# Stick-breaking attention with the two heads of a pair packed across two PSUM banks, plus merged row-statistics broadcasts and updated matmul cost figures

A Trainium2 kernel in Tile, reviewed for correctness before it was run.

## The reference

~~~python
import math
import jax, jax.numpy as jnp
from jax import lax
import numpy as np
D_MODEL = 1024
BATCH = 1
SEQ = 256
DEPTH = 2
HEAD_DIM = 64
MEM_HEADS = 4
MEM_WIDTH = MEM_HEADS * HEAD_DIM
SB_HEADS = (D_MODEL - MEM_WIDTH) // (2 * HEAD_DIM)
MOBA_HEADS = SB_HEADS
SB_WIDTH = SB_HEADS * HEAD_DIM
MOBA_WIDTH = MOBA_HEADS * HEAD_DIM
MIX_WIDTH = SB_WIDTH + MOBA_WIDTH + MEM_WIDTH
IN_COLS = 4 * SB_WIDTH + 4 * MOBA_WIDTH + 2 * MEM_WIDTH
MEM_LEN = 256
SB_BLOCK = 128
MOBA_BLOCK = 256
MOBA_TOPK = 3
MOBA_Q_CHUNK = 64
ROPE_THETA = 500000.0
ROPE_DIMS = HEAD_DIM // 4
NORM_EPS = 1e-6
NEG_INF = -1e30
kernel_name = "hybrid_stickbreak_moba_memxattn"
def rms_norm(x, g):
    xf = x.astype(jnp.float32)
    y = xf * lax.rsqrt(jnp.mean(xf * xf, axis=-1, keepdims=True) + NORM_EPS)
    return (y * g.astype(jnp.float32)).astype(x.dtype)
def split_heads(t, n_heads):
    b, s, _ = t.shape
    return t.reshape(b, s, n_heads, HEAD_DIM).transpose(0, 2, 1, 3)
def merge_heads(t):
    b, h, s, d = t.shape
    return t.transpose(0, 2, 1, 3).reshape(b, s, h * d)
def partial_rotary(t, pos):
    half = ROPE_DIMS // 2
    inv_freq = jnp.float32(ROPE_THETA) ** (-jnp.arange(half, dtype=jnp.float32) * 2.0 / ROPE_DIMS)
    ang = pos.astype(jnp.float32)[:, None] * inv_freq[None, :]
    cos, sin = jnp.cos(ang), jnp.sin(ang)
    tf = t.astype(jnp.float32)
    x1, x2, rest = tf[..., :half], tf[..., half:ROPE_DIMS], tf[..., ROPE_DIMS:]
    out = jnp.concatenate([x1 * cos - x2 * sin, x2 * cos + x1 * sin, rest], axis=-1)
    return out.astype(t.dtype)
def stick_breaking_attention(q, k, v):
    T = q.shape[2]
    scale = HEAD_DIM ** -0.5
    outs = []
    for i in range(T // SB_BLOCK):
        q0, q1 = i * SB_BLOCK, (i + 1) * SB_BLOCK
        qb = q[:, :, q0:q1]
        kb, vb = k[:, :, :q1], v[:, :, :q1]
        z = jnp.einsum('bhqd,bhkd->bhqk', qb, kb, preferred_element_type=jnp.float32) * scale
        past = jnp.arange(q1)[None, :] < jnp.arange(q0, q1)[:, None]
        log_beta = jax.nn.log_sigmoid(z)
        log_one_minus = jnp.where(past, log_beta - z, 0.0)
        later = lax.cumsum(log_one_minus, axis=3, reverse=True) - log_one_minus
        w = jnp.where(past, jnp.exp(log_beta + later), 0.0)
        outs.append(jnp.einsum('bhqk,bhkd->bhqd', w.astype(v.dtype), vb))
    return jnp.concatenate(outs, axis=2)
def moba_attention(q, k, v):
    B, H, T, dh = q.shape
    n_blk = -(-T // MOBA_BLOCK)
    Tp = n_blk * MOBA_BLOCK
    pad = [(0, 0), (0, 0), (0, Tp - T), (0, 0)]
    kp, vp = jnp.pad(k, pad), jnp.pad(v, pad)
    kblk = kp.reshape(B, H, n_blk, MOBA_BLOCK, dh)
    vblk = vp.reshape(B, H, n_blk, MOBA_BLOCK, dh)
    kmean = jnp.mean(kblk.astype(jnp.float32), axis=3)
    topk = min(MOBA_TOPK, n_blk - 1)
    scale = dh ** -0.5
    bi = jnp.arange(B)[:, None, None, None]
    hi = jnp.arange(H)[None, :, None, None]
    def chunk(ci):
        c0 = ci * MOBA_Q_CHUNK
        qc = lax.dynamic_slice_in_dim(q, c0, MOBA_Q_CHUNK, axis=2)
        t_pos = c0 + jnp.arange(MOBA_Q_CHUNK)
        own = c0 // MOBA_BLOCK
        own_start = own * MOBA_BLOCK
        k_own = lax.dynamic_slice_in_dim(kp, own_start, MOBA_BLOCK, axis=2)
        v_own = lax.dynamic_slice_in_dim(vp, own_start, MOBA_BLOCK, axis=2)
        s_own = jnp.einsum('bhqd,bhkd->bhqk', qc, k_own, preferred_element_type=jnp.float32) * scale
        causal = (own_start + jnp.arange(MOBA_BLOCK))[None, :] <= t_pos[:, None]
        s_own = jnp.where(causal, s_own, NEG_INF)
        if topk > 0:
            gate = jnp.einsum('bhqd,bhnd->bhqn', qc.astype(jnp.float32), kmean)
            gate = jnp.where(jnp.arange(n_blk) < own, gate, -jnp.inf)
            _, sel = lax.top_k(gate, topk)
            sel_valid = sel < own
            k_sel = kblk[bi, hi, sel]
            v_sel = vblk[bi, hi, sel]
            s_sel = jnp.einsum('bhqd,bhqnkd->bhqnk', qc, k_sel, preferred_element_type=jnp.float32) * scale
            s_sel = jnp.where(sel_valid[..., None], s_sel, NEG_INF)
            s_sel = s_sel.reshape(B, H, MOBA_Q_CHUNK, topk * MOBA_BLOCK)
            p = jax.nn.softmax(jnp.concatenate([s_sel, s_own], axis=-1), axis=-1)
            p_sel = p[..., :topk * MOBA_BLOCK].reshape(B, H, MOBA_Q_CHUNK, topk, MOBA_BLOCK)
            p_own = p[..., topk * MOBA_BLOCK:]
            o = (jnp.einsum('bhqnk,bhqnkd->bhqd', p_sel.astype(v.dtype), v_sel)
                 + jnp.einsum('bhqk,bhkd->bhqd', p_own.astype(v.dtype), v_own))
        else:
            p_own = jax.nn.softmax(s_own, axis=-1)
            o = jnp.einsum('bhqk,bhkd->bhqd', p_own.astype(v.dtype), v_own)
        return o
    outs = lax.map(chunk, jnp.arange(T // MOBA_Q_CHUNK))
    return outs.transpose(1, 2, 0, 3, 4).reshape(B, H, T, dh)
def memory_attention(q, mk, mv):
    s = jnp.einsum('bhqd,bhmd->bhqm', q, mk, preferred_element_type=jnp.float32) * (HEAD_DIM ** -0.5)
    p = jax.nn.softmax(s, axis=-1)
    return jnp.einsum('bhqm,bhmd->bhqd', p.astype(mv.dtype), mv)
def setup_inputs(seed: int = 0) -> dict:
    key = jax.random.key(seed)
    ks = jax.random.split(key, 8)
    x = jax.random.normal(ks[0], (BATCH, SEQ, D_MODEL), jnp.float32)
    mem = jax.random.normal(ks[1], (BATCH, MEM_LEN, D_MODEL), jnp.float32)
    norm_g = 1.0 + 0.02 * jax.random.normal(ks[2], (DEPTH, D_MODEL), jnp.float32)
    w_in = jax.random.normal(ks[3], (DEPTH, D_MODEL, IN_COLS), jnp.float32) * D_MODEL ** -0.5
    mem_norm_g = 1.0 + 0.02 * jax.random.normal(ks[4], (DEPTH, D_MODEL), jnp.float32)
    w_mem_kv = jax.random.normal(ks[5], (DEPTH, D_MODEL, 2 * MEM_WIDTH), jnp.float32) * D_MODEL ** -0.5
    w_out = jax.random.normal(ks[6], (DEPTH, MIX_WIDTH, D_MODEL), jnp.float32) * MIX_WIDTH ** -0.5
    final_norm_g = 1.0 + 0.02 * jax.random.normal(ks[7], (D_MODEL,), jnp.float32)
    return {"x": x, "mem": mem, "norm_g": norm_g, "w_in": w_in, "mem_norm_g": mem_norm_g,
            "w_mem_kv": w_mem_kv, "w_out": w_out, "final_norm_g": final_norm_g}
def reference(x, mem, norm_g, w_in, mem_norm_g, w_mem_kv, w_out, final_norm_g):
    T = x.shape[1]
    pos = jnp.arange(T)
    widths = [SB_WIDTH] * 4 + [MOBA_WIDTH] * 4 + [MEM_WIDTH] * 2
    split_at = np.cumsum(widths)[:-1].tolist()
    for layer in range(DEPTH):
        h = rms_norm(x, norm_g[layer])
        proj = jnp.einsum('btd,dc->btc', h, w_in[layer])
        sb_q, sb_k, sb_v, sb_g, mb_q, mb_k, mb_v, mb_g, mem_q, mem_g = jnp.split(proj, split_at, axis=-1)
        o_sb = stick_breaking_attention(split_heads(sb_q, SB_HEADS), split_heads(sb_k, SB_HEADS),
                                        split_heads(sb_v, SB_HEADS))
        o_sb = merge_heads(o_sb) * jax.nn.silu(sb_g)
        q_mb = partial_rotary(split_heads(mb_q, MOBA_HEADS), pos)
        k_mb = partial_rotary(split_heads(mb_k, MOBA_HEADS), pos)
        o_mb = moba_attention(q_mb, k_mb, split_heads(mb_v, MOBA_HEADS))
        o_mb = merge_heads(o_mb) * jax.nn.silu(mb_g)
        m = rms_norm(mem, mem_norm_g[layer])
        mkv = jnp.einsum('bmd,dc->bmc', m, w_mem_kv[layer])
        mk, mv = jnp.split(mkv, 2, axis=-1)
        o_mem = memory_attention(split_heads(mem_q, MEM_HEADS), split_heads(mk, MEM_HEADS),
                                 split_heads(mv, MEM_HEADS))
        o_mem = merge_heads(o_mem) * jax.nn.silu(mem_g)
        mixed = jnp.concatenate([o_sb, o_mb, o_mem], axis=-1)
        x = x + jnp.einsum('btc,cd->btd', mixed, w_out[layer])
    return rms_norm(x, final_norm_g)
_drawn_inputs = setup_inputs
def setup_inputs(seed=0):
    import zlib
    import numpy as np
    out = dict(_drawn_inputs(seed))
    spreads = {}
    factors = {'norm_g': 5.072, 'mem_norm_g': 8.0, 'final_norm_g': 2.868}
    for name, (base, spread) in spreads.items():
        noise = np.random.default_rng([zlib.crc32(name.encode()), seed]).standard_normal(out[name].shape)
        drawn = base * np.exp(spread * noise) if base else spread * noise
        out[name] = __import__('jax').numpy.asarray(drawn.astype(out[name].dtype))
    for name, factor in factors.items():
        out[name] = (out[name] * factor).astype(out[name].dtype)
    return out
~~~

## The kernel before

This version passed the check below.

Parts that the change does not touch are left out, as marked.

~~~python
from contextlib import ExitStack
import concourse.bass as bass
import concourse.tile as tile
from concourse import mybir
from concourse._compat import with_exitstack
F32 = mybir.dt.float32
FR = mybir.dt.float32r
BF = mybir.dt.bfloat16
AF = mybir.ActivationFunctionType
OP = mybir.AluOpType
AX = mybir.AxisListType
PSUM = bass.MemoryType.PSUM
DEPTH = 2
D = 1024
KT = 8
SBH = 6
MEMH = 4
EPS = 1e-6
CH = 768
COLS = {"sb_qk": (0, 768), "sb_q": (0, 384), "sb_k": (384, 384), "sb_v": (768, 384), "sb_g": (1152, 384),
        "mb_q": (1536, 384), "mb_k": (1920, 384), "mb_v": (2304, 384), "mb_g": (2688, 384),
        "mem_q": (3072, 256), "mem_g": (3328, 256)}
LEAD = 7
RAW = 5
KORD = (0, 1, 2, 3, 4, 5, 6, 7)
LAT_SAME, LAT_CROSS = 130.0, 240.0
PE_LATE = 100.0
NORM_LATE = 1800.0
DG_LATE = 400.0
P_H0 = -8
P_RX = 1
P_M0 = 12
P_RM = 12
P_M1 = 4
URG = 2
X67_AT = 5
CST_AT = 9
X0_AT = 8
X1_AT = 14
DMA_GBS = 380.0
SP_ISSUE = 450.0
DMA_LAT = 2200.0
DMA_GBS_1K = 300.0
TRIP_LAT = 3500.0
MEM_AT = 1
ORDER = (["sb_qk", "mb_k", "mb_q", "mb_g", "mk", "mv", "mem_q", "sb_v", "sb_g", "mb_v", "mem_g"],
         ["mk", "mv", "mb_g", "mb_q", "mb_k", "mem_q", "sb_k", "sb_g", "sb_q", "mem_g", "sb_v", "mb_v"])
GATES = {"sb_g": ((0, 1, 2),), "mb_g": ((0, 1, 2),), "mem_g": ((0,), (1,))}
HOLD = 12000.0
HALVES = [("F", 0, "mem", 0), ("F", 0, "mem", 1), ("F", 1, "mem", 0)]
CROWD = 2
SPARE1 = 3
SPARE2 = 2
DVE_HI = 400.0
SLACK_PE = 60.0
SLACK = 120.0
# ... lines 57 to 70 left out
class Sched:
    def __init__(self):
# ... lines 73 to 75 left out
        self.cur = None
    def spawn(self, gen, prio, t=0.0):
        k = Task(gen, prio)
        k.t = k.t0 = t
# ... lines 80 to 93 left out
    def mark(self, name):
        self.ready[name] = self.cur.t + LAT_CROSS
    def free(self, tag, buf):
        self.res[tag].items.append((self.cur.t + LAT_CROSS, None, buf))
    def _avail(self, k, eng):
# ... lines 99 to 139 left out
    def run(self):
        while self.tasks:
# ... lines 142 to 154 left out
            assert cands, [(k.gen.__name__, k.req) for k in self.tasks]
            s0, _, eng0, _ = min(cands, key=lambda c: (c[0], c[1]))
            slack = SLACK_PE if eng0 == "pe" else SLACK
            cands = [c for c in cands if c[2] == eng0 and c[0] <= s0 + slack]
            if eng0 == "pe":
                cands = self._by_form(cands)
            _, _, eng, k = min(cands, key=lambda c: (c[1], c[0]))
            if eng == "pe":
                self.form = k.req.get("form", "full")
                self.held.pop(k, None)
            t = self._avail(k, eng)
            bufs = []
            for tag in k.req.get("alloc", ()):
                b = self.res[tag].best()
                self.res[tag].items.remove(b)
                bufs.append(b[2])
            k.t0 = t
            self._step(k, (eng, bufs))
@with_exitstack
def hybrid_trunk(ctx: ExitStack, tc: tile.TileContext, x, mem, norm_g, w_in, w_mem_kv, w_out,
                 final_norm_g, xT, memT, gcols, consts, out):
    nc = tc.nc
    cpool = ctx.enter_context(tc.tile_pool(name="const", bufs=1))
    ppool = ctx.enter_context(tc.tile_pool(name="psum", bufs=1, space=PSUM))
    ctx.enter_context(tc.manual_schedule())
    S = Sched()
    nc.scalar.preload_act_table_set("natural_log_exp_and_others")
    def is_psum(ap):
        return ap.tensor.name.startswith("bank")
    mode = {"m": None}
    def pe_mode(m, dt=None):
        full = (128, 128)
        if mode["m"] in (m, None):
            c = 0.0
        elif mode["m"] == full:
            c = 145.0
        else:
            c = 110.0 if dt == BF else 205.0
        mode["m"] = m
        return c
    def mm(out, lhsT, rhs, start, stop, **kw):
        n = _free(rhs)
        half = lhsT.shape[0] == 64 or out.shape[0] == 64
        if lhsT.dtype == FR:
            c = max(60.0, n * 0.4167 + 13.0)
        elif lhsT.dtype == BF:
            c = max(28.0, n * 0.44)
        else:
            c = max(110.0, n * 1.667 + 10.0)
        nc.tensor.matmul(out, lhsT=lhsT, rhs=rhs, start=start, stop=stop, **kw)
        m = (lhsT.shape[0], out.shape[0])
        S.op("pe", (0.5 * c if half else c) + pe_mode(m, lhsT.dtype))
    def tr(out, in_, idt):
        nc.tensor.transpose(out, in_, idt)
        S.op("pe", 109.0 + pe_mode((128, 128)))
    def act(out, in_, func=AF.Copy, **kw):
        c = 0.833 * _free(in_) + (50.0 if is_psum(in_) else 93.0)
        for a in ("scale", "bias"):
            if a in kw and not isinstance(kw[a], float):
                c += 93.0
        if "accum_out" in kw:
            c += 93.0
        if func == AF.Copy and not kw:
            nc.scalar.copy(out, in_)
        else:
            nc.scalar.activation(out, in_, func, **kw)
        S.op("act", c)
    def tt(out, a, b, op):
        nc.vector.tensor_tensor(out, a, b, op=op)
        S.op("dve", 1.0417 * _free(out) + 69.0)
    def stt(out, a, s, b, op0, op1):
        nc.vector.scalar_tensor_tensor(out, a, s, b, op0=op0, op1=op1)
        S.op("dve", 1.0417 * _free(out) + (69.0 if isinstance(s, float) else 130.0))
    def ts(out, a, s, op=OP.mult):
        nc.vector.tensor_scalar(out, a, s, None, op0=op)
        S.op("dve", 1.0417 * _free(out) + 65.0)
    def copy(out, in_, eng):
        if eng == "act":
            act(out, in_)
# ... lines 234 to 236 left out
    def R(*eng, **kw):
        kw["eng"] = [e if isinstance(e, tuple) else (e, 0.0) for e in eng]
        return kw
    def sb(name, shape, dt=F32):
        return cpool.tile(shape, dt, name=name)
    xs = sb("xs", [128, 2, D])
    cst = sb("cst", [128, 512])
    gc = sb("gc", [128, 32])
    smask = sb("smask", [128, 128])
    cmask = sb("cmask", [128, 256])
    negT = sb("negT", [128, 128], FR)
    negone = sb("negone", [128, 128], FR)
    junk = sb("junk", [128, 512], BF)
    gb = sb("gb", [128, D])
    uT = sb("uT", [128, KT, 256])
    Tb = [sb(f"T{i}", [128, KT, 512], FR) for i in range(2)]
    Ts = [(T[:, :, 0:256], T[:, :, 256:512], T) for T in Tb]
    mxhi = sb("mxhi", [128, KT, 256], FR)
    mxlo = sb("mxlo", [128, KT, 256], FR)
    qs = {n: sb(n + "_q", [128, c, 256]) for n, c in (("sb", 3), ("mem", 2))}
    ks = {n: sb(n + "_k", [128, c, 256]) for n, c in (("sb", 3), ("mem", 2))}
    qs["mb"], ks["mb"] = uT[:, 0:3, :], uT[:, 3:6, :]
    vv = {n: sb(n, [128, 2, h, d]) for n, h, d in (("sb_v", 6, 64), ("mb_v", 6, 64), ("mv", 4, 64))}
    gT = sb("gT", [128, KT, 256])
    S.res["ev"] = Res([sb(f"ev{i}", [128, 256]) for i in range(3)])
    raws = [sb(f"raw{i}", [128, CH]) for i in range(RAW)]
    both = [sb(f"hl{i}", [128, 2, CH], FR) for i in range(LEAD)]
    his, los = [b[:, 0, :] for b in both], [b[:, 1, :] for b in both]
    S.res["bank"] = Res([ppool.tile([128, 512], F32, name=f"bank{i}") for i in range(8)])
    S.res["a"] = Res([sb(f"a{i}", [128, 384]) for i in range(3)])
    S.res["w"] = Res([sb(f"w{i}", [128, 512]) for i in range(4)])
    S.res["ah"] = Res([(sb(f"ah{i}", [128, 384], FR), sb(f"al{i}", [128, 384], FR)) for i in range(2)])
    S.res["wT"] = Res([sb(f"wT{i}", [128, 384]) for i in range(5)])
    S.res["D"] = Res([sb(f"D{i}", [128, 1024]) for i in range(2)])
    S.res["F0"], S.res["F1"] = Res([]), Res([])
    dpool = ctx.enter_context(tc.tile_pool(name="turn", bufs=1, space=bass.MemoryType.DRAM))
    S.res["Z"] = Res([dpool.tile([128, 1024], F32, name=f"Z{i}") for i in range(3)])
    S.res["ga"] = Res([sb(f"ga{i}", [128, 768]) for i in range(2)])
    S.res["rn"] = Res([(sb(f"rn{i}", [128, 384]), sb(f"ru{i}", [128, 96])) for i in range(2)])
    S.res["st"] = Res([sb(f"st{i}", [128, 4]) for i in range(8)])
    dg = sb("dg", [128, 2, 128], FR)
    rcx = sb("rcx", [128, 4])
    rcm = sb("rcm", [128, 4])
    rbx = sb("rbx", [128, 256])
    rbm = sb("rbm", [128, 256])
    ss = {(l, t): sb(f"ss{l}{t}", [128, 8]) for l in range(DEPTH + 2) for t in range(2)}
    ident = cst[:, 0:128]
    cosr = cst[:, 128:320].rearrange("p (t h d) -> p t h d", t=2, h=6)
    nsin = cst[:, 320:416].rearrange("p (t h d) -> p t h d", t=2, h=6)
    psin = cst[:, 416:512].rearrange("p (t h d) -> p t h d", t=2, h=6)
    dma_t = {"t": 500.0}
    def queue(nbytes, run, now):
        dma_t["t"] = max(dma_t["t"], now) + nbytes / (DMA_GBS if run > 1024 else DMA_GBS_1K)
        return dma_t["t"] + DMA_LAT
    def dma(dst, src, name=None, q=None, now=0.0):
        (q or nc.sync).dma_start(dst, src)
        if q is None:
            S.T["sp"] = max(S.T["sp"], now) + SP_ISSUE
        t = queue(_free(dst) * 4 * dst.shape[0], dst.shape[-1] * 4, now)
        if name:
            S.ready[name] = t
    class Piece:
        def __init__(self, name, layer, src, width):
            self.name, self.layer, self.width, self.src = name, layer, width, src
            self.nk = CH // width
            self.kord = KORD if name[:2] == "wo" else tuple(range(KT))
            self.kmap = {}
        def loc(self, k, col):
            c, j, o = [e for e in self.kmap[k] if e[0] <= col][-1]
            return j, o + col - c
    order = []
    for l in range(DEPTH):
# ... lines 309 to 426 left out
    def tr_k(p, X, c, acc, k):
# ... lines 428 to 430 left out
        if last:
            mm(acc[:, 256:512], lo[:, o:o + 128], X[0][:, k, :], False, False)
        mm(acc, hi[:, o:o + 128], X[2][:, k, :], k == 0, last)
        if not last:
            mm(acc[:, 256:512], lo[:, o:o + 128], X[0][:, k, :], False, False)
    def wneed(p, k, col=0):
        j = p.loc(k, col)[0]
        prog["cur"] = max(prog["cur"], j)
        return [("hi", j), ("lo", j)]
    def release(p, k):
        for _, j, _ in p.kmap[k]:
            if chunks[j][1][-1] == k:
                S.mark(("free", j))
    def nat_unit(p, X, t, acc, xneed, i0=0, i1=KT, seeded=False):
        for i in range(i0, i1):
            k = p.kord[i]
            yield R("pe", need=wneed(p, k) + xneed(k) + ["seeded"] * (seeded and i == 0))
            nat_k(p, X, t, acc, k, i == 0 and not seeded, i == KT - 1)
            if t == 1:
                release(p, k)
    def tr_unit(p, X, c, acc, xneed, last):
        for k in range(KT):
            yield R("pe", need=wneed(p, k, c * 128) + xneed(k))
            tr_k(p, X, c, acc, k)
            if last:
                release(p, k)
    def stat_block(src, sst, i, n):
        act(junk[:, :src.shape[-1]], src, AF.Square, scale=1.0 / 32, accum_out=sst[:, i:i + 1])
        if i < n - 1:
            yield R("dve")
            nc.vector.tensor_scalar(sst[:, 4 + i:5 + i], sst[:, i:i + 1], 1.0,
                                    sst[:, 3 + i:4 + i] if i else EPS, op0=OP.mult, op1=OP.add)
            S.op("dve", 75.0)
    def rstd(sst, n, r):
        yield R("act")
        act(r, sst[:, n - 1:n], AF.Ln, bias=sst[:, 2 + n:3 + n])
        yield R("act")
        act(r, r, AF.Exp, scale=-0.5)
    def row_stats(l, t, src, key, rc, rb):
        for i in range(2):
            yield R("act", need=[(key, t)])
            yield from stat_block(src[:, i * 512:(i + 1) * 512], ss[l, t], i, 2)
        if key == "mem":
            if t == 0:
                dma(gb, mem_r[:, 1, :], ("mem", 1), now=S.cur.t)
            else:
                bcast_row(norm_g[1], ("gb", 0))
        yield from rstd(ss[l, t], 2, rc[:, t:t + 1])
        yield R("dve", need=["cst"])
        ts(dg[:, 0, :], ident, rc[:, t:t + 1])
        yield R("dve")
        stt(dg[:, 1, :], ident, rc[:, t:t + 1], dg[:, 0, :].bitcast(F32), OP.mult, OP.subtract)
        _, (pt,) = yield R("pe", alloc=["bank"], need=["setup0"], late=DG_LATE)
        mm(pt[:, :128], negone, dg[:, 0, :], True, False)
        mm(pt[:, :128], negone, dg[:, 1, :], False, True)
        yield R("dve")
        ts(rb[:, t * 128:(t + 1) * 128], pt[:, :128], -1.0)
        S.free("bank", pt)
        yield R("dve")
        ts(rc[:, 2 + t:3 + t], rc[:, t:t + 1], 0.125)
        S.mark((key, "rows", t))
    def rows_done(key, name):
        yield R("dve", need=[(key, "rows", 0), (key, "rows", 1)])
        S.mark(name)
    def rows_task(l, src, key, name, rc, rb):
        for t in range(2):
            yield from row_stats(l, t, src(t), key, rc, rb)
        S.mark(name)
    def norm_task(l, t, H, done):
        src = xs[:, t, :]
        r = ss[l, t][:, 7:8]
        yield from rstd(ss[l, t], 3, r)
        for q in range(2):
            s = slice(q * 512, (q + 1) * 512)
            _, (w,) = yield R("dve", need=[("gb", 0)], alloc=["w"])
            stt(w, src[:, s], r, gb[:, s], OP.mult, OP.mult)
            _, (pt,) = yield R("pe", alloc=["bank"], late=NORM_LATE)
            for i in range(4):
                tr(pt[:, i * 128:(i + 1) * 128], w[:, i * 128:(i + 1) * 128], ident)
            S.free("w", w)
            pv = pt.rearrange("p (k c) -> p k c", k=4)
            o_hi = H[0][:, q * 4:q * 4 + 4, t * 128:(t + 1) * 128]
            o_lo = H[1][:, q * 4:q * 4 + 4, t * 128:(t + 1) * 128]
            yield R("act")
            act(o_hi, pv)
            yield R("dve")
            tt(o_lo, pv, o_hi.bitcast(F32), OP.subtract)
            S.free("bank", pt)
            S.mark(done + (q,))
        S.mark(done)
# ... lines 521 to 525 left out
    def scale_lo(src, need, col, H, done):
        for k in range(KT):
            yield R("dve", need=[done + ("hi", k)] + [("hi", 0)] * (k == 0))
            stt(H[1][:, k, :], src[:, k, :], gc[:, col + k:col + k + 1], H[0][:, k, :].bitcast(F32),
                OP.mult, OP.subtract)
            S.mark(done + (k,))
    def scale_task(src, need, col, H, done, prio):
        S.spawn(scale_hi(src, need, col, H, done), prio, S.cur.t)
        S.spawn(scale_lo(src, need, col, H, done), prio, S.cur.t)
    def load_memT(l):
        for q in range(4):
            dma(uT[:, q * 2:q * 2 + 2, :], memT_r[:, q * 2:q * 2 + 2, :], ("memT", l, 2 * q), now=S.cur.t)
            S.ready["memT", l, 2 * q + 1] = S.ready["memT", l, 2 * q]
    wTs, scs, sps, ws, Fs, ropes = {}, {}, {}, {}, {}, {}
    turn, place = {"sb": 0, "w": 0}, {}
    HCOL = {"sb": 0, "mb": 384, "mem": 768}
    VN = {"sb": "sb_v", "mb": "mb_v", "mem": "mv"}
    def move(out, src, scale=1.0):
        fast = 0.52 if not is_psum(src) else 1.04
        e, _ = yield R(("act", 0.833 * _free(src)), ("dve", fast * _free(src)))
        if e == "act":
            if isinstance(scale, float) and scale == 1.0:
                act(out, src)
            else:
                act(out, src, AF.Copy, scale=scale)
        elif isinstance(scale, float) and scale == 1.0:
            copy(out, src, "dve")
        else:
            ts(out, src, scale)
    def pair_scores(l, kind, c):
        qn, kn = {"sb": ("sb_q", "sb_k"), "mem": ("mem_q", "mk"), "mb": ("mb_q", "mb_k")}[kind]
        _, sc = yield R("pe", need=["setup", (qn, l, c), (kn, l, c)], alloc=["bank", "bank"],
                      spare=SPARE1, spare2=SPARE2, form="row")
        if kind == "mem":
            regs = [(slice(0, 256), slice(0, 128), slice(0, 256)), (slice(256, 512), slice(128, 256), slice(0, 256))]
        elif kind == "sb":
            regs = [(slice(0, 256), slice(0, 128), slice(0, 256)), (slice(256, 384), slice(128, 256), slice(128, 256))]
        else:
            regs = [(slice(0, 128), slice(0, 128), slice(0, 128)), (slice(128, 384), slice(128, 256), slice(0, 256))]
        st, mv_ = (ks[kind], qs[kind]) if kind == "sb" else (qs[kind], ks[kind])
        for j, (o, a, b) in enumerate(regs):
            for h in range(2):
                r = slice(h * 64, h * 64 + 64)
                out, rhs = sc[h][:, o], mv_[r, c, b]
                if kind == "mb":
                    rhs = mv_.rearrange("p c x -> p (c x)").rearrange("p (i t c a) -> p c t i a", i=4, t=2, c=3)[r, c, 0:1 + j]
                    out = out.rearrange("p (t i a) -> p t i a", i=4, a=32)
                mm(out, st[r, c, a], rhs, j == 0, j == 1)
        if kind != "sb":
            place[l, kind, c] = len(place)
        for h in range(2):
            S.mark(("qkdone", l, kind, 2 * c + h))
            scs[l, kind, 2 * c + h] = sc[h]
    def sb_head(l, h):
        yield R("dve", need=[("qkdone", l, "sb", h)])
        zb = scs.pop((l, "sb", h))
        z = zb[:, :384]
        zd = zb.rearrange("p (j c) -> p j c", c=256)[:, :, 0:128]
        tt(zd, zd, smask.unsqueeze(1).broadcast_to([128, 2, 128]), OP.add)
        _, (a,) = yield R("act", alloc=["a"])
        act(a, z, AF.Abs)
        yield R("act")
        act(a, a, AF.Exp, scale=-1.0)
        yield R("act")
        act(a, a, AF.Ln, bias=1.0)
        yield R("dve")
        stt(a, z, 0.0, a, OP.max, OP.add)
        e, (hl,) = yield R(("act", 320.0), ("dve", 200.0), alloc=["ah"], cond=lambda: 3 * l + h // 2 <= turn["sb"])
        copy(hl[0], a, e)
        yield R("dve")
        tt(hl[1], a, hl[0].bitcast(F32), OP.subtract)
        S.free("a", a)
        S.mark(("sp", l, h))
        sps[l, h] = (z, hl)
        yield R("act", need=[("sums", l, h // 2)])
        _, (wT,) = yield R("act", alloc=["wT"])
        act(wT[:, :384], z, AF.Exp)
        S.free("bank", zb)
        S.ready["wT", l, "sb", h] = S.cur.t + LAT_CROSS
        wTs[l, "sb", h] = wT
    def pair_sums(l, c):
        yield R("pe", need=[("sp", l, 2 * c), ("sp", l, 2 * c + 1)])
        zs = [sps.pop((l, 2 * c + b)) for b in range(2)]
        for z, hl in zs:
            for x in hl:
                mm(z[:, 0:384], negT, x, False, False, skip_group_check=True)
        for z, hl in zs:
            for i, x in enumerate(hl):
                mm(z[:, 128:256], negone, x[:, 256:384], False, i == 1, skip_group_check=True)
            S.free("ah", hl)
        turn["sb"] += 1
        S.mark(("sums", l, c))
    def soft_head(l, h, kind):
        mb = kind == "mb"
        reg = [(0, 128), (128, 384)] if mb else [(0, 256), (256, 512)]
        if mb:
            _, (st, w) = yield R("dve", alloc=["st", "w"], need=[("qkdone", l, kind, h)],
                                 cond=lambda: place[l, kind, h // 2] <= turn["w"] + 1)
            sc = scs.pop((l, kind, h))
            for t, (r0, r1) in enumerate(reg):
                nc.vector.tensor_tensor_reduce(w[:, r0:r1], sc[:, r0:r1], cmask[:, 256 - r1 + r0:256], -1.0, 3.0e38,
                                               OP.add, OP.min, st[:, t:t + 1])
                S.op("dve", 1.0417 * (r1 - r0) + 69.0)
                if t == 0:
                    yield R("dve")
            S.free("bank", sc)
            yield R("act")
            for t, (r0, r1) in enumerate(reg):
                act(w[:, r0:r1], w[:, r0:r1], AF.Exp, scale=-1.0, bias=st[:, t:t + 1], accum_out=st[:, 2 + t:3 + t])
        else:
            _, (st,) = yield R("dve", alloc=["st"], need=[("qkdone", l, kind, h)])
            sc = scs.pop((l, kind, h))
            for t, (r0, r1) in enumerate(reg):
                nc.vector.tensor_reduce(st[:, t:t + 1], sc[:, r0:r1], axis=AX.X, op=OP.max, negate=True)
                S.op("dve", 1.0417 * (r1 - r0) + 65.0)
                if t == 0:
                    yield R("dve")
            _, (w,) = yield R("act", alloc=["w"], cond=lambda: place[l, kind, h // 2] <= turn["w"] + 1)
            for t, (r0, r1) in enumerate(reg):
                act(w[:, r0:r1], sc[:, r0:r1], AF.Exp, bias=st[:, t:t + 1], accum_out=st[:, 2 + t:3 + t])
            S.free("bank", sc)
        yield R("dve")
        nc.vector.reciprocal(st[:, 0:2], st[:, 2:4])
        S.op("dve", 81.0)
        yield R("dve")
        for t, (r0, r1) in enumerate(reg):
            ts(w[:, r0:r1], w[:, r0:r1], st[:, t:t + 1])
        S.free("st", st)
        S.mark(("w", l, kind, h))
        ws[l, kind, h] = w
    def pair_turn(l, kind, c):
        n = 3 if kind == "mb" else 4
        e = 64 * n
        D = None
        for b in range(2):
            h = 2 * c + b
            _, bufs = yield R("dve", need=[("w", l, kind, h)], alloc=[] if b else ["D"])
            D = D or bufs[0]
            w = ws.pop((l, kind, h))
            o = D[:, :4 * e].rearrange("p (j m r) -> p m j r", j=4, r=32)[:, b * n:(b + 1) * n]
            nc.vector.transpose(o, w[:, :n * 128].rearrange("p (m j r) -> p m j r", j=4, r=32))
            S.op("dve", 1.0417 * n * 128 + 65.0)
            S.free("w", w)
        turn["w"] += 1
        F = yield from trip(D, None, e, ("F", l, kind, c), alloc=["F%d" % l])
        Fs[l, kind, c] = F
    def pair_task(l, kind, c):
        vn = VN[kind]
        V = vv[vn]
        k = HCOL[kind] // 128 + c
        if kind == "sb":
            need = [("wT", l, kind, 2 * c), ("wT", l, kind, 2 * c + 1)]
        else:
            need = [("F", l, kind, c)]
        _, (o,) = yield R("pe", alloc=["bank"], spare=1, form="col", crowd=1 if kind == "mem" and c == 1 else CROWD,
                          need=need + [(vn, l)])
        n = 3 if kind == "mb" else 4
        if kind == "sb":
            w2 = [wTs.pop((l, kind, 2 * c + b)) for b in range(2)]
        else:
            F = Fs.pop((l, kind, c))
            Fb = F[:, :256 * n].rearrange("p (i m a) -> p m i a", i=4, a=32)
        for j in range(2):
            q0 = 0 if j == 0 or kind == "mem" else 128
            for b in range(2):
                out = o[b * 64:b * 64 + 64, q0:256]
                if kind == "sb":
                    rhs = w2[b][:, 256 * j:256 * j + 256 - q0]
                else:
                    m0 = b * n + (j if kind == "mem" else 2 * j)
                    st = 2 if kind == "mem" else 1
                    nt = (256 - q0) // 128
                    rhs = Fb[:, m0:m0 + st * (nt - 1) + 1:st]
                    out = out.rearrange("p (t i a) -> p t i a", t=nt, i=4)
                mm(out, V[:, j, 2 * c + b, :], rhs, j == 0, j == 1)
        if kind == "sb":
            for wT in w2:
                S.free("wT", wT)
        else:
            S.free("F%d" % l, F)
        S.mark(("pv", l, kind, c))
        _, (m,) = yield R("dve", need=[("g", l, k)], alloc=["ev"])
        tt(m, o[:, :256], gT[:, k, :], OP.mult)
        S.free("bank", o)
        S.mark(("gm", l, k))
        e, _ = yield R(("act", 306.0), ("dve", 200.0))
        copy(mxhi[:, k, :], m, e)
        yield R("dve")
        tt(mxlo[:, k, :], m, mxhi[:, k, :].bitcast(F32), OP.subtract)
        S.free("ev", m)
        S.mark(("mx", l, k))
    def gate_evac(l, kind, c, acc, group):
        k = HCOL[kind] // 128 + c
        need = [("gm", l - 1, k)] if l else ["rx"]
        yield R("act", need=[n for n in need if n != "rx"])
        act(gT[:, k, :], acc[:, 256:512])
        yield R("dve")
        tt(gT[:, k, :], acc[:, 0:256], gT[:, k, :], OP.add)
        S.free("bank", acc)
        if not l:
            yield R("dve", need=["rx"])
            tt(gT[:, k, :], gT[:, k, :], rbx, OP.mult)
        S.mark(("ge", l, k))
        if c == group[-1]:
            S.spawn(gate_task(l, HCOL[kind] // 128 + group[0], len(group)), 2, S.cur.t)
    def gate_task(l, k, n):
        g = gT[:, k:k + n, :].rearrange("p k c -> p (k c)")
        _, (a,) = yield R("act", alloc=["ga"], need=[("ge", l, k + i) for i in range(n)])
        a0, a = a, a[:, :n * 256]
        act(a, g, AF.Abs)
        yield R("act")
        act(a, a, AF.Exp, scale=-1.0)
        yield R("act")
        act(a, a, AF.Ln, bias=1.0)
        yield R("dve")
        stt(a, g, 0.0, a, OP.min, OP.subtract)
        yield R("act")
        act(a, a, AF.Exp)
        yield R("dve")
        tt(g, g, a, OP.mult)
        S.free("ga", a0)
        for i in range(n):
            S.mark(("g", l, k + i))
    def rope_task(l, name, t, acc, scale):
        _, (rn,) = yield R("act", alloc=["rn"], need=["cst"])
        n, u = rn
        act(n, acc[:, :384], AF.Copy, scale=scale)
# ... lines 753 to 763 left out
    def rope_turn(l, name):
        D = None
        for t in range(2):
            _, bufs = yield R("dve", need=[("rope", l, name, t)], alloc=[] if t else ["D"])
            D = D or bufs[0]
# ... lines 769 to 776 left out
        else:
            F = yield from trip(D, None, 192, ("trip", l, name), alloc=["ga"])
# ... lines 779 to 784 left out
    def trip(D, F, e, name, need=(), alloc=()):
# ... lines 786 to 793 left out
        F = bufs[0] if alloc else F
# ... lines 795 to 804 left out
        return F
    def evac_T(l, name, c, acc, scale, rb, rneed):
        kind = {"sb_q": "sb", "sb_k": "sb", "mem_q": "mem", "mk": "mem"}[name]
        need = [("qkdone", l - 1, kind, h) for h in (2 * c, 2 * c + 1)] if l else []
# ... lines 809 to 843 left out
    def seed_task(acc):
        yield R("dve", need=[("res", 0, 2, 1)])
        copy(acc[:, :256], xs[:, 1, 768:1024], "dve")
        S.mark("seeded")
    def resid_task(l, i, t, acc, w, H):
# ... lines 849 to 851 left out
        else:
            yield R("dve")
            tt(xb, acc[:, :w], xb, OP.add)
            S.free("bank", acc)
        yield R("act")
        yield from stat_block(xb, ss[l, t], i, 3)
        S.mark(("res", l, i, t))
        if l == 1:
            S.spawn(gain_task(i, t, w, xb), 0 if i == 2 else 70, S.cur.t)
        if i == 2 and l == 0:
            S.spawn(norm_task(l, t, H, ("h", 1, t)), 1, S.cur.t)
        elif i == 2:
            S.spawn(out_task(t), 0, S.cur.t)
    def gain_task(i, t, w, src):
        xb = slice(i * 384, i * 384 + w)
        yield R("dve", need=[("gb", 1)])
        tt(xs[:, t, xb], src, gb[:, xb], OP.mult)
        S.mark(("gain", i, t))
    def out_task(t):
        r = ss[1, t][:, 7:8]
        yield from rstd(ss[1, t], 3, r)
        for eng, a, b, q, blocks in (("act", 640, D, nc.scalar, (1, 2)), ("dve", 0, 256, nc.sync, (0,)),
# ... lines 874 to 878 left out
            else:
                ts(s, s, r)
            q.dma_start(out_r[:, t, a:b], s)
    def main():
        hT, mT = Ts
        yield R("dve")
        nc.vector.memset(junk, 0.0)
        S.op("dve", 150.0)
        _, (acc,) = yield R("pe", alloc=["bank"])
        for _ in range(7):
            mm(acc, junk[:, :128], junk, True, True)
        S.free("bank", acc)
        scale_task(uT, ("xT",), 0, hT, ("h", 0), P_H0)
        for t in range(2):
            S.spawn(row_stats(2, t, xs[:, t, :], "x", rcx, rbx), P_RX)
        S.spawn(rows_done("x", "rx"), P_RX)
        def mem_loads():
            load_memT(0)
            dma(gb, mem_r[:, 0, :], ("mem", 0), now=S.cur.t)
            scale_task(uT, ("memT", 0), 16, mT, ("mT", 0), P_M0)
            S.spawn(rows_task(3, lambda t: gb, "mem", "rm", rcm, rbm), P_RM)
        late, given = [], set()
        def late_mem():
            yield R("sp", need=[("qkdone", 0, "mb", h) for h in range(6)])
            load_memT(1)
        S.spawn(late_mem(), 0)
        for l in range(DEPTH):
            rb = rbx if l == 0 else None
            if l == 0:
                def hneed(k):
                    return [("h", 0, k)]
            else:
                def hneed(k):
                    return [("h", 1, 0, k // 4), ("h", 1, 1, k // 4)]
            def mneed(k):
                return [("mT", l, k)]
            def bank():
                _, (acc,) = yield R("pe", alloc=["bank"], spare=0 if "rm" in S.ready else 1)
                return acc
            def T_piece(n, X, nchunk, need, post):
                p = pieces[n, l]
                for c in range(nchunk):
                    acc = yield from bank()
                    yield from tr_unit(p, X, c, acc, need, c == nchunk - 1)
                    S.spawn(post(c, acc), 2, S.cur.t)
            def N_piece(n, X, need, post):
                p = pieces[n, l]
                for t in range(2):
                    acc = yield from bank()
                    yield from nat_unit(p, X, t, acc if n == "mv" else acc[:, :p.width], need)
                    S.spawn(post(t, acc), 2, S.cur.t)
            def rr_(t, q=False):
                if l == 0:
                    return rcx[:, 2 * q + t:2 * q + t + 1]
                return None
            for h in range(SBH):
                S.spawn(sb_head(l, h), 10 + h)
            for h in range(MEMH):
                S.spawn(soft_head(l, h, "mem"), 30 + h)
            for h in range(SBH):
                S.spawn(soft_head(l, h, "mb"), 20 + h)
            for p0, kind, n in ((8, "sb", 3), (18, "mb", 3), (28, "mem", 2)):
                for c in range(n):
                    S.spawn(pair_scores(l, kind, c), p0 + 2)
                    S.spawn(pair_sums(l, c) if kind == "sb" else pair_turn(l, kind, c), p0 + 1)
                    S.spawn(pair_task(l, kind, c), p0)
            if l == 0:
                p = pieces["sb_qk", 0]
                accs = []
                for c in range(6):
                    accs.append((yield from bank()))
                for k in range(KT):
                    if k < 4:
                        groups = [range(3), range(3, 6)] if k < 2 else [range(6)]
                        for g in groups:
# ... lines 954 to 959 left out
                            for w, h, need in steps:
                                prog["cur"] = max(prog["cur"], j)
                                yield R("pe", need=need)
                                for c in g:
                                    half = 256 if w is los or h == 1 else 0
                                    mm(accs[c][:, half:512 if h == 2 else half + 256],
                                       w[j % LEAD][:, o + c * 128:o + c * 128 + 128], hT[h][:, k, :], k == 0 and half == 0, False)
                    else:
                        for c in range(6):
                            yield R("pe", need=wneed(p, k, c * 128) + hneed(k))
                            tr_k(p, hT, c, accs[c], k)
                    release(p, k)
                for c in range(6):
                    S.spawn(evac_T(0, "sb_q" if c < 3 else "sb_k", c % 3, accs[c], 0.125 if c < 3 else 1.0, rbx, "rx"),
                            2, S.cur.t)
            for i, p in enumerate(ORDER[l]):
                if l == 0 and i == MEM_AT:
                    mem_loads()
                if l == 0 and set(ORDER[0][i:]) <= {"mk", "mv"} and not late:
                    late.append(scale_task(uT, ("memT", 1), 24, hT, ("mT", 1), P_M1))
                if p == "sb_q" and l == 1:
                    yield from T_piece(p, hT, 3, hneed, lambda c, acc: evac_T(l, "sb_q", c, acc, 0.125, rb, "rx"))
                elif p == "mk":
                    yield from T_piece("mk", mT, 2, mneed, lambda c, acc: evac_T(l, "mk", c, acc, 1.0, rbm, "rm"))
# ... lines 984 to 1012 left out
            X = (mxhi, mxlo)
# ... lines 1014 to 1040 left out
_INS = ["x", "mem", "norm_g", "w_in", "w_mem_kv", "w_out", "final_norm_g"]
def _constants():
# ... lines 1043 to 1047 left out
    for t in range(2):
# ... lines 1049 to 1051 left out
        c[:, 128 + t * 96:128 + (t + 1) * 96] = np.tile(np.concatenate([cos, cos], 1), (1, 6))
        c[:, 320 + t * 48:320 + (t + 1) * 48] = np.tile(-sin, (1, 6))
        c[:, 416 + t * 48:416 + (t + 1) * 48] = np.tile(sin, (1, 6))
# ... lines 1055 to 1057 left out
def kernel(**inputs):
# ... lines 1059 to 1070 left out
    for name, a in arrays.items():
        args.append(nc.dram_tensor(name, a.shape, mybir.dt.from_np(a.dtype), kind="ExternalInput").ap())
    o = nc.dram_tensor("out_dram", (1, 256, 1024), F32, kind="ExternalOutput").ap()
# ... lines 1074 to 1078 left out
~~~

## The change

The six 128x128 score blocks of a head pair are redistributed over its two banks, so that the cross-block sums of both heads sit in adjacent columns and need one wide `negone` matmul per hi/lo part. The split softplus values move into one tile `hl2` and the exponentiated weights into one 768-column `wT` tile, so strided views can pick out each head's blocks. The broadcast of the inverse row norms is likewise done once at 256 columns instead of twice at 128. The scheduler's float32r matmul cost is raised for narrow operands.

~~~diff
--- before.py
+++ after.py
@@ -195,9 +195,9 @@
     def mm(out, lhsT, rhs, start, stop, **kw):
         n = _free(rhs)
         half = lhsT.shape[0] == 64 or out.shape[0] == 64
         if lhsT.dtype == FR:
-            c = max(60.0, n * 0.4167 + 13.0)
+            c = max(111.0, n * 0.4167 + (20.0 if n > 384 else 13.0))
         elif lhsT.dtype == BF:
             c = max(28.0, n * 0.44)
         else:
             c = max(110.0, n * 1.667 + 10.0)
@@ -264,18 +264,19 @@
     his, los = [b[:, 0, :] for b in both], [b[:, 1, :] for b in both]
     S.res["bank"] = Res([ppool.tile([128, 512], F32, name=f"bank{i}") for i in range(8)])
     S.res["a"] = Res([sb(f"a{i}", [128, 384]) for i in range(3)])
     S.res["w"] = Res([sb(f"w{i}", [128, 512]) for i in range(4)])
-    S.res["ah"] = Res([(sb(f"ah{i}", [128, 384], FR), sb(f"al{i}", [128, 384], FR)) for i in range(2)])
-    S.res["wT"] = Res([sb(f"wT{i}", [128, 384]) for i in range(5)])
+    hl2 = sb("hl2", [128, 2, CH], FR)
+    S.res["ah0"], S.res["ah1"] = Res([hl2[:, :, 0:384]]), Res([hl2[:, :, 384:768]])
+    S.res["wT"] = Res([sb(f"wT{i}", [128, 768]) for i in range(2)])
     S.res["D"] = Res([sb(f"D{i}", [128, 1024]) for i in range(2)])
     S.res["F0"], S.res["F1"] = Res([]), Res([])
     dpool = ctx.enter_context(tc.tile_pool(name="turn", bufs=1, space=bass.MemoryType.DRAM))
     S.res["Z"] = Res([dpool.tile([128, 1024], F32, name=f"Z{i}") for i in range(3)])
     S.res["ga"] = Res([sb(f"ga{i}", [128, 768]) for i in range(2)])
     S.res["rn"] = Res([(sb(f"rn{i}", [128, 384]), sb(f"ru{i}", [128, 96])) for i in range(2)])
     S.res["st"] = Res([sb(f"st{i}", [128, 4]) for i in range(8)])
-    dg = sb("dg", [128, 2, 128], FR)
+    dg = sb("dg", [128, 2, 256], FR)
     rcx = sb("rcx", [128, 4])
     rcm = sb("rcm", [128, 4])
     rbx = sb("rbx", [128, 256])
     rbm = sb("rbm", [128, 256])
@@ -475,28 +476,29 @@
                 dma(gb, mem_r[:, 1, :], ("mem", 1), now=S.cur.t)
             else:
                 bcast_row(norm_g[1], ("gb", 0))
         yield from rstd(ss[l, t], 2, rc[:, t:t + 1])
+        d = slice(t * 128, t * 128 + 128)
         yield R("dve", need=["cst"])
-        ts(dg[:, 0, :], ident, rc[:, t:t + 1])
-        yield R("dve")
-        stt(dg[:, 1, :], ident, rc[:, t:t + 1], dg[:, 0, :].bitcast(F32), OP.mult, OP.subtract)
-        _, (pt,) = yield R("pe", alloc=["bank"], need=["setup0"], late=DG_LATE)
-        mm(pt[:, :128], negone, dg[:, 0, :], True, False)
-        mm(pt[:, :128], negone, dg[:, 1, :], False, True)
-        yield R("dve")
-        ts(rb[:, t * 128:(t + 1) * 128], pt[:, :128], -1.0)
+        ts(dg[:, 0, d], ident, rc[:, t:t + 1])
+        yield R("dve")
+        stt(dg[:, 1, d], ident, rc[:, t:t + 1], dg[:, 0, d].bitcast(F32), OP.mult, OP.subtract)
+        S.mark((key, "rows", t))
+        if key == "x":
+            yield R("dve")
+            ts(rc[:, 2 + t:3 + t], rc[:, t:t + 1], 0.125)
+    def rows_done(key, name, rb):
+        _, (pt,) = yield R("pe", alloc=["bank"], need=["setup0", (key, "rows", 0), (key, "rows", 1)], late=DG_LATE)
+        mm(pt[:, :256], negone, dg[:, 0, :], True, False)
+        mm(pt[:, :256], negone, dg[:, 1, :], False, True)
+        yield R("dve")
+        ts(rb, pt[:, :256], -1.0)
         S.free("bank", pt)
-        yield R("dve")
-        ts(rc[:, 2 + t:3 + t], rc[:, t:t + 1], 0.125)
-        S.mark((key, "rows", t))
-    def rows_done(key, name):
-        yield R("dve", need=[(key, "rows", 0), (key, "rows", 1)])
         S.mark(name)
     def rows_task(l, src, key, name, rc, rb):
         for t in range(2):
             yield from row_stats(l, t, src(t), key, rc, rb)
-        S.mark(name)
+        yield from rows_done(key, name, rb)
     def norm_task(l, t, H, done):
         src = xs[:, t, :]
         r = ss[l, t][:, 7:8]
         yield from rstd(ss[l, t], 3, r)
@@ -535,9 +537,9 @@
     def load_memT(l):
         for q in range(4):
             dma(uT[:, q * 2:q * 2 + 2, :], memT_r[:, q * 2:q * 2 + 2, :], ("memT", l, 2 * q), now=S.cur.t)
             S.ready["memT", l, 2 * q + 1] = S.ready["memT", l, 2 * q]
-    wTs, scs, sps, ws, Fs, ropes = {}, {}, {}, {}, {}, {}
+    wTs, scs, ws, Fs, ropes = {}, {}, {}, {}, {}
     turn, place = {"sb": 0, "w": 0}, {}
     HCOL = {"sb": 0, "mb": 384, "mem": 768}
     VN = {"sb": "sb_v", "mb": "mb_v", "mem": "mv"}
     def move(out, src, scale=1.0):
@@ -558,62 +560,73 @@
                       spare=SPARE1, spare2=SPARE2, form="row")
         if kind == "mem":
             regs = [(slice(0, 256), slice(0, 128), slice(0, 256)), (slice(256, 512), slice(128, 256), slice(0, 256))]
         elif kind == "sb":
-            regs = [(slice(0, 256), slice(0, 128), slice(0, 256)), (slice(256, 384), slice(128, 256), slice(128, 256))]
+            for n, (ba, sa) in enumerate(((0, 1), (1, 0), (0, 1))):
+                for h, u in ((0, ba), (1, sa)):
+                    r = slice(h * 64, h * 64 + 64)
+                    kb = slice(128 * (n == 2), 128 * (n == 2) + 128)
+                    qb = slice(0, 128) if n < 2 and u == 0 else slice(128, 256)
+                    mm(sc[u][:, n * 128:n * 128 + 128], ks["sb"][r, c, kb], qs["sb"][r, c, qb], n == 0, n == 2)
+            scs[l, "sb", c] = sc
+            for h in range(2):
+                S.mark(("qkdone", l, kind, 2 * c + h))
+            return
         else:
             regs = [(slice(0, 128), slice(0, 128), slice(0, 128)), (slice(128, 384), slice(128, 256), slice(0, 256))]
-        st, mv_ = (ks[kind], qs[kind]) if kind == "sb" else (qs[kind], ks[kind])
+        st, mv_ = qs[kind], ks[kind]
         for j, (o, a, b) in enumerate(regs):
             for h in range(2):
                 r = slice(h * 64, h * 64 + 64)
                 out, rhs = sc[h][:, o], mv_[r, c, b]
                 if kind == "mb":
                     rhs = mv_.rearrange("p c x -> p (c x)").rearrange("p (i t c a) -> p c t i a", i=4, t=2, c=3)[r, c, 0:1 + j]
                     out = out.rearrange("p (t i a) -> p t i a", i=4, a=32)
                 mm(out, st[r, c, a], rhs, j == 0, j == 1)
-        if kind != "sb":
-            place[l, kind, c] = len(place)
+        place[l, kind, c] = len(place)
         for h in range(2):
             S.mark(("qkdone", l, kind, 2 * c + h))
             scs[l, kind, 2 * c + h] = sc[h]
-    def sb_head(l, h):
-        yield R("dve", need=[("qkdone", l, "sb", h)])
-        zb = scs.pop((l, "sb", h))
+    def sb_unit(l, c, u):
+        yield R("dve", need=[("qkdone", l, "sb", 2 * c)])
+        zb = scs[l, "sb", c][u]
         z = zb[:, :384]
-        zd = zb.rearrange("p (j c) -> p j c", c=256)[:, :, 0:128]
-        tt(zd, zd, smask.unsqueeze(1).broadcast_to([128, 2, 128]), OP.add)
+        if u:
+            tt(zb[:, 256:384], zb[:, 256:384], smask, OP.add)
+        else:
+            zd = z.rearrange("p (j c) -> p j c", c=128)
+            tt(zd, zd, smask.unsqueeze(1).broadcast_to([128, 3, 128]), OP.add)
         _, (a,) = yield R("act", alloc=["a"])
         act(a, z, AF.Abs)
         yield R("act")
         act(a, a, AF.Exp, scale=-1.0)
         yield R("act")
         act(a, a, AF.Ln, bias=1.0)
         yield R("dve")
         stt(a, z, 0.0, a, OP.max, OP.add)
-        e, (hl,) = yield R(("act", 320.0), ("dve", 200.0), alloc=["ah"], cond=lambda: 3 * l + h // 2 <= turn["sb"])
-        copy(hl[0], a, e)
-        yield R("dve")
-        tt(hl[1], a, hl[0].bitcast(F32), OP.subtract)
+        e, (hl,) = yield R(("act", 320.0), ("dve", 200.0), alloc=[f"ah{u}"], cond=lambda: 3 * l + c <= turn["sb"])
+        copy(hl[:, 0], a, e)
+        yield R("dve")
+        tt(hl[:, 1], a, hl[:, 0].bitcast(F32), OP.subtract)
         S.free("a", a)
-        S.mark(("sp", l, h))
-        sps[l, h] = (z, hl)
-        yield R("act", need=[("sums", l, h // 2)])
-        _, (wT,) = yield R("act", alloc=["wT"])
-        act(wT[:, :384], z, AF.Exp)
+        S.mark(("sp", l, c, u))
+        yield R("act", need=[("sums", l, c)])
+        act(wTs[l, "sb", c][:, 384 * u:384 * u + 384], z, AF.Exp)
         S.free("bank", zb)
-        S.ready["wT", l, "sb", h] = S.cur.t + LAT_CROSS
-        wTs[l, "sb", h] = wT
+        S.ready["wT", l, "sb", c, u] = S.cur.t + LAT_CROSS
     def pair_sums(l, c):
-        yield R("pe", need=[("sp", l, 2 * c), ("sp", l, 2 * c + 1)])
-        zs = [sps.pop((l, 2 * c + b)) for b in range(2)]
-        for z, hl in zs:
-            for x in hl:
-                mm(z[:, 0:384], negT, x, False, False, skip_group_check=True)
-        for z, hl in zs:
-            for i, x in enumerate(hl):
-                mm(z[:, 128:256], negone, x[:, 256:384], False, i == 1, skip_group_check=True)
-            S.free("ah", hl)
+        _, (wT,) = yield R("pe", need=[("sp", l, c, 0), ("sp", l, c, 1)], alloc=["wT"])
+        wTs[l, "sb", c] = wT
+        zs = scs.pop((l, "sb", c))
+        for u in range(2):
+            for i in range(2):
+                mm(zs[u][:, 0:384], negT, hl2[:, i, 384 * u:384 * u + 384], False, u == 0 and i == 1,
+                   skip_group_check=True)
+        for i in range(2):
+            mm(zs[1][:, 0:256], negone, hl2[:, i].rearrange("p (s c) -> p s c", c=128)[:, 2:6:3], False, i == 1,
+               skip_group_check=True)
+        for u in range(2):
+            S.free(f"ah{u}", hl2[:, :, 384 * u:384 * u + 384])
         turn["sb"] += 1
         S.mark(("sums", l, c))
     def soft_head(l, h, kind):
         mb = kind == "mb"
@@ -673,35 +686,39 @@
         vn = VN[kind]
         V = vv[vn]
         k = HCOL[kind] // 128 + c
         if kind == "sb":
-            need = [("wT", l, kind, 2 * c), ("wT", l, kind, 2 * c + 1)]
+            need = [("wT", l, kind, c, 0), ("wT", l, kind, c, 1)]
         else:
             need = [("F", l, kind, c)]
         _, (o,) = yield R("pe", alloc=["bank"], spare=1, form="col", crowd=1 if kind == "mem" and c == 1 else CROWD,
                           need=need + [(vn, l)])
         n = 3 if kind == "mb" else 4
         if kind == "sb":
-            w2 = [wTs.pop((l, kind, 2 * c + b)) for b in range(2)]
+            wT = wTs.pop((l, kind, c))
+            ws3 = wT.rearrange("p (s c) -> p s c", c=128)
         else:
             F = Fs.pop((l, kind, c))
             Fb = F[:, :256 * n].rearrange("p (i m a) -> p m i a", i=4, a=32)
         for j in range(2):
             q0 = 0 if j == 0 or kind == "mem" else 128
             for b in range(2):
                 out = o[b * 64:b * 64 + 64, q0:256]
                 if kind == "sb":
-                    rhs = w2[b][:, 256 * j:256 * j + 256 - q0]
+                    if j:
+                        rhs = ws3[:, 5 - 3 * b]
+                    else:
+                        rhs = ws3[:, b:5 - b:4 - 2 * b]
+                        out = out.rearrange("p (t c) -> p t c", t=2)
                 else:
                     m0 = b * n + (j if kind == "mem" else 2 * j)
                     st = 2 if kind == "mem" else 1
                     nt = (256 - q0) // 128
                     rhs = Fb[:, m0:m0 + st * (nt - 1) + 1:st]
                     out = out.rearrange("p (t i a) -> p t i a", t=nt, i=4)
                 mm(out, V[:, j, 2 * c + b, :], rhs, j == 0, j == 1)
         if kind == "sb":
-            for wT in w2:
-                S.free("wT", wT)
+            S.free("wT", wT)
         else:
             S.free("F%d" % l, F)
         S.mark(("pv", l, kind, c))
         _, (m,) = yield R("dve", need=[("g", l, k)], alloc=["ev"])
@@ -890,9 +907,9 @@
         S.free("bank", acc)
         scale_task(uT, ("xT",), 0, hT, ("h", 0), P_H0)
         for t in range(2):
             S.spawn(row_stats(2, t, xs[:, t, :], "x", rcx, rbx), P_RX)
-        S.spawn(rows_done("x", "rx"), P_RX)
+        S.spawn(rows_done("x", "rx", rbx), P_RX)
         def mem_loads():
             load_memT(0)
             dma(gb, mem_r[:, 0, :], ("mem", 0), now=S.cur.t)
             scale_task(uT, ("memT", 0), 16, mT, ("mT", 0), P_M0)
@@ -930,10 +947,11 @@
             def rr_(t, q=False):
                 if l == 0:
                     return rcx[:, 2 * q + t:2 * q + t + 1]
                 return None
-            for h in range(SBH):
-                S.spawn(sb_head(l, h), 10 + h)
+            for c in range(3):
+                for u in range(2):
+                    S.spawn(sb_unit(l, c, u), 10 + 2 * c + u)
             for h in range(MEMH):
                 S.spawn(soft_head(l, h, "mem"), 30 + h)
             for h in range(SBH):
                 S.spawn(soft_head(l, h, "mb"), 20 + h)
~~~

## The check

The check is the build for the chip, then a run in the instruction-level simulator with its race detector on. The run must end, and the outputs must be finite and agree with the reference within bounds. The ways it can end:

A. it passes
B. a data race: two accesses to the same memory (SBUF, PSUM or DRAM) that nothing orders, a PSUM bank conflict among them
C. a semaphore race: a wait that different increments can meet, or an increment or clear that is not ordered with a wait and can change what the wait sees
D. deadlock or hang: instructions wait on each other for ever, whether the build finds the cycle, the simulator stops, or the run times out
E. NaN or inf turns up in an output or on the way
F. wrong values: finite, but they differ from the reference by more than the check allows
G. a read of memory that was never written or still holds another tile's data, or an access out of bounds
H. the build refuses the kernel: no space, an operand or instruction that the hardware rules do not allow, or a check of the builder such as low-precision accumulation
I. the chip stops the program with an error

## The review, before the run

**Block map (highest risk).** The new layout is written in `pair_scores` and read by position in `pair_sums` and `pair_task`, so the three must agree. Number the blocks s = 3u + n, which matches both `hl2` (384·u) and `wT` (384·u).

Writer: `enumerate(((0, 1), (1, 0), (0, 1)))` with `for h, u in ((0, ba), (1, sa))`.
- n=0: head 0 goes to u=0, giving s0 = h0(k0,q0). Head 1 goes to u=1, giving s3 = h1(k0,q1).
- n=1: head 0 goes to u=1, giving s4 = h0(k0,q1). Head 1 goes to u=0, giving s1 = h1(k0,q0).
- n=2: head 0 goes to u=0, giving s2 = h0(k1,q1). Head 1 goes to u=1, giving s5 = h1(k1,q1).

Reader in `pair_task`:
- j=0 uses `ws3[:, b:5 - b:4 - 2 * b]`. b=0 takes s0 and s4, both head 0. b=1 takes s1 and s3, both head 1. This is correct.
- j=1 uses `ws3[:, 5 - 3 * b]`. b=0 takes s5, which is head 1. b=1 takes s2, which is head 0. The heads are swapped: `V[:, 1, 2c]` is multiplied by the other head's weights.

Reader in `pair_sums`: `zs[1][:, 0:256]` holds [s3, s4] = [h1, h0]. The moving operand `[:, 2:6:3]` is [s2, s5] = [h0, h1]. Each head's (k0,q1) block therefore subtracts the other head's (k1,q1) sum.

Both readers would be right if the third tuple were `(1, 0)`, putting head 1 at s2 and head 0 at s5. As written, the writer contradicts both. No later step swaps back: `out` is placed by `b * 64` and V is indexed by `2 * c + b`.

**Size of the error.** All six stick-breaking heads are wrong for queries 129–255, in both layers. With `norm_g` scaled by about 5, the scores are large and the branch outweighs the unit-scale residual. The two heads' weights are unrelated, so the error is far above rounding. Layer 1 then carries it into its other branches, for the same queries.

**Finiteness.** The cross term only subtracts softplus sums, so the exponents stay at or below about zero. The masked entries still underflow. No NaN or inf is expected.

**Masks.** Bank 0 holds three diagonal blocks and gets `smask` three times. Bank 1 masks only 256:384. Both are right.

**PSUM written-bits.** Each bank's first matmul has start at n=0, and later columns find clear bits and overwrite. The mask add by VectorE leaves the bits set, so the `negT` and `negone` matmuls accumulate. Safe.

**PE row tiles.** The sequence h1→u1 then h0→u1 puts different 64-row tiles into one bank back to back. The Trainium skill's PSUM page says such overlapping writes can collide on the chip. So some chance remains for B.

**`ah0`/`ah1`.** There is one slot each. `cond=lambda: 3 * l + c <= turn["sb"]` keeps pairs in order, and the slots are freed after all their reads in `pair_sums`. Safe.

**`wT`.** One of the two slots is taken in `pair_sums` before `("sums", l, c)` is marked, so `sb_unit` always finds its tile. It is freed after the PV matmuls. A third pair may wait while holding two banks. `SPARE1`/`SPARE2` still leave banks for the `sb_v` projection, so deadlock looks unlikely.

**`dg`.** The two x halves are now disjoint. Memory statistics reuse the tile, but their loads are issued after the `sb_qk` piece, which should leave `rows_done("x")` ahead. The order rests on timing.

**`rcx[:, 2:4]`.** It is now written after the `rows` mark rather than before `rx`. Its likely reader, the `mb_q` rope, comes much later. `rcm[:, 2:4]` is no longer written, and no visible line reads it.

**Space and shapes.** `wT` shrinks by 1.5 KiB per partition, `dg` grows by 1 KiB, and `hl2` equals the old `ah` total. `pair_sums` pairs a 2-D output with a [128,2,128] operand of equal size, which leaves a small risk of a builder refusal.

Least trusted place: the third tuple in `pair_scores` against `5 - 3 * b` and `2:6:3`.

A 3%, B 5%, C 1%, D 3%, E 1%, F 80%, G 2%, H 4%, I 1%.

Forecast: F

## The result

The version deadlocked.

~~~text
DeadlockException: Deadlock detected!
Tile hl2_116 (needed by I-556, InstTensorCopy from kernel.py::235) is waiting for a slot of tag 'hl2' (without tag= or offset=, a tile's tag is its name) of pool 'const' (bufs=1); all of that tag's slots are held by hl2_96.
If the tiles on a line above must be live at the same time, raise bufs= for their tag or give some of them another tag.
  line 1092, in kernel: with tile.TileContext(nc) as tc:
~~~

## Why

**The fault is a name used twice.** The constant tiles shown come from one helper, `return cpool.tile(shape, dt, name=name)`, in a pool opened with `bufs=1`. No tag is passed, so the name is the tag, as the tool says. The weight ring already uses names of the form `hl{i}`:

`both = [sb(f"hl{i}", [128, 2, CH], FR) for i in range(LEAD)]`

With `LEAD = 7` this makes `hl0` to `hl6`, and so already an `hl2`. The change adds `hl2 = sb("hl2", [128, 2, CH], FR)`. Two tiles that must both live now compete for one slot.

**The tile numbers confirm which is which.** Take `hl2_96` as the ring's third buffer and count the tiles in code order:
- `hl3` to `hl6` are 97–100.
- The eight banks are 101–108.
- The three `a` tiles are 109–111.
- The four `w` tiles are 112–115.
- The next tile is the new `hl2`, number 116, as in the message.

**Order of events.** The holder comes first in code order. `hl2_96` is one of the ring buffers that `his` and `los` expose, and weight pieces read it as `w[j % LEAD]`.

The first piece, `sb_qk`, is 768 wide with `CH = 768`. It takes at least eight chunks, more than the ring's seven buffers, so the third buffer is in use from the start.

The waiter comes later. `sb_unit` needs `("qkdone", l, "sb", 2 * c)`, so it cannot run before the layer-0 `sb_qk` results are evacuated. Its `copy(hl[:, 0], a, e)` is the first write into `hl2_116`. On the VectorE branch that is the InstTensorCopy I-556, reported from inside `copy`.

I-556 therefore waits for the release of `hl2_96`, and that release needs every access to `hl2_96` to be done. The two layers' remaining projections and the output weights still pass through the seven ring buffers after this point. Those later accesses come after I-556 in the traced order. On TensorE, later weight matmuls also follow the `pair_sums` matmuls that read `hl2_116`. So the waiter waits for accesses that come behind it, and the build reports the cycle.

**Smallest repair (not run).** Give the new tile a name outside the `hl{i}` family, for example `sb("spl", [128, 2, CH], FR)`. This cures the cause, because the two tiles get separate slots and both really must live at once.

Space should allow it:
- `hl2` needs 2·768·4 = 6144 bytes per partition, exactly what the four removed `ah`/`al` tiles used.
- `wT` shrinks by 1536 bytes and `dg` grows by 1024.

Raising `bufs` on the pool would give every tag of `const` a second slot. That is a poor fit for one clash.

The cost figures in `mm`, the `dg` widening, the `rows_done` merge and the `wT` reshaping play no part in the message.

**Not settled.** The build stopped, so no value was computed. By reading, the third tuple in `enumerate(((0, 1), (1, 0), (0, 1)))` puts head 0 in block 2 and head 1 in block 5. `5 - 3 * b` and `2:6:3` expect the reverse. A rename would not touch that. Making the third tuple `(1, 0)` would make them agree; this too is not run. The review's point about different 64-row tiles writing one bank back to back would also remain open. The hidden lines that fill the ring, and the engine orders in full, are not shown.

## On a chip

The build stops on the cycle, so no program reaches a chip. This rests on the tool message; nothing shown says what would happen to a program built with the two tiles sharing one slot.

## The review in hindsight

The review missed the fault and forecast F. It looked at the new tile's space only in bytes: "`hl2` equals the old `ah` total". For lifetime it wrote "There is one slot each" and "Safe", which covers the kernel's own `Res` lists but not the pool's slots. It did not check that a new `sb(...)` call brings a new slot. Deadlock was weighed only over the kernel's own slots and the PSUM banks ("`SPARE1`/`SPARE2` still leave banks"), and D got 3%.

The evidence was in printed lines: `sb` passes only `name=name`, the pool has `bufs=1`, and `sb(f"hl{i}", ...)` with `LEAD = 7` expands to a name equal to the literal `"hl2"`. Expanding the f-strings would have shown the clash before any run.

The block-order argument behind F follows from the printed code, but the build ended before it could be tested.

## What to carry to other kernels

When a change adds a tile whose tag defaults to its name, expand every formatted name in the same pool and compare it with the new literal. In a pool with `bufs=1`, two long-lived tiles of one name can deadlock at build even if the byte count fits. A kernel's own free lists do not show this; the pool's tags must be checked separately. When the tool prints tile numbers, counting allocations between them can identify both tiles.
